# A change to a kernel

A Trainium2 kernel in raw Bass. Each change is traced through the code before it is run; then its result is given, and at the end why.

## The inputs

From the reference program:

~~~python
D_MODEL = 1024
BATCH = 1
SEQ = 256
DEPTH = 2
N_HEADS = 16
HEAD_DIM = D_MODEL // N_HEADS
MOBA_BLOCK = 256
MOBA_TOPK = 3
Q_CHUNK = 32
ROPE_THETA = 10000.0
RWKV_HEAD = 64
RWKV_HEADS = D_MODEL // RWKV_HEAD
DECAY_LORA = 64
AAA_LORA = 64
GATE_LORA = 128
LNX_EPS = 64e-5
D_FF = ((8 * D_MODEL // 3 + 127) // 128) * 128
CONV_WIDTH = 3
N_MIXERS = 2
N_ATTN_LAYERS = (DEPTH + N_MIXERS - 1) // N_MIXERS
N_RWKV_LAYERS = DEPTH // N_MIXERS
RMS_EPS = 1e-6
_first_inputs = first_inputs
_narrow_inputs = first_inputs
CHUNK = 64
Q_BLOCK = 128
MEM_LEN = 256
ROPE_THETA_2 = 500000.0
LN_EPS = 1e-5
DEEPNORM_ALPHA = (2.0 * DEPTH) ** 0.25
DEEPNORM_BETA = (8.0 * DEPTH) ** -0.25
DIFF_HEADS = 8
DIFF_HEAD_DIM = 64
DIFF_ROPE_DIM = DIFF_HEAD_DIM // 4
MLA_HEADS = 8
MLA_Q_RANK = 256
MLA_KV_RANK = 256
MLA_ROPE_DIM = 32
MLA_NOPE_DIM = 96
MLA_V_DIM = 128
IDX_HEADS = 16
IDX_DIM = 64
IDX_ROPE_DIM = IDX_DIM // 4
IDX_TOPK_MAX = 256
MEM_HEADS = 4
N_GROUPS = 4
EXPERTS_PER_GROUP = 4
def setup_inputs(seed=0):
    out = dict(first_inputs(seed))
    for name, value in second_inputs(seed + 1).items():
        if name != "x":
            out[name + "_2"] = value
    return out
def setup_inputs(seed=0):
    import zlib
    import numpy as np
    out = dict(_drawn_inputs(seed))
    spreads = {}
    factors = {'a_lambda_2': 8.0,
     'a_subln_g_2': 8.0,
     'b_q_norm_g_2': 8.0,
     'b_kv_norm_g_2': 8.0,
     'moe_b_group_2': 8.0,
     'moe_b_expert_2': 8.0}
    for name, (base, spread) in spreads.items():
        noise = np.random.default_rng([zlib.crc32(name.encode()), seed]).standard_normal(out[name].shape)
        drawn = base * np.exp(spread * noise) if base else spread * noise
        out[name] = jnp.asarray(drawn.astype(out[name].dtype))
    for name, factor in factors.items():
        out[name] = (out[name] * factor).astype(out[name].dtype)
    return out
~~~

## The kernel

This version passes the check below. Parts that the changes do not touch are left out, as marked.

~~~python
import math
from collections import namedtuple
from contextlib import ExitStack, contextmanager
import numpy as np
import concourse.bass as bass
from concourse import mybir
F32 = mybir.dt.float32
F32R = mybir.dt.float32r
I32 = mybir.dt.int32
ALU = mybir.AluOpType
ACT = mybir.ActivationFunctionType
AX = mybir.AxisListType.X
P = 128
SEQ = 256
D = 1024
T = SEQ // P
KD = D // P
# ... lines 18 to 24 left out
SLOTS_E = 64
# ... lines 26 to 29 left out
CHUNK = 64
NCH = SEQ // CHUNK
HEADS, HD = 16, 64
ALPHA = 4.0 ** 0.25
LN_EPS, RMS_EPS, LNX_EPS = 1e-5, 1e-6, 64e-5
# ... lines 35 to 55 left out
class Signal:
    def __init__(self, sem):
        self.sem, self.base, self.count = sem, 0, 0
    def up(self, step=1, runs=1):
        self.count += step * runs
        return self.sem
    def at(self, n):
        return self.base + n
def build_program(nc, d, out):
    with ExitStack() as ctx:
        def sb(name, shape, dt=F32):
            return ctx.enter_context(nc.sbuf_tensor(name, shape, dt))
        ring = sb("ring", [P, SLOTS, UNIT])
        h = sb("h", [P, T, D])
        xT = sb("xT", [P, KD, SEQ])
        rows = sb("rows", [P, 2, D])
        ident = sb("ident", [P, P])
        cols = sb("cols", [P, N_COLS])
        mask = sb("mask", [P, T, SEQ])
        cos0, sin0 = sb("cos0", [P, T, HD]), sb("sin0", [P, T, HD])
        cosd, sind = sb("cosd", [P, T, DIFF_ROPE]), sb("sind", [P, T, DIFF_ROPE])
        cosr, sinr = sb("cosr", [P, T, MLA_ROPE]), sb("sinr", [P, T, MLA_ROPE])
# ... lines 78 to 84 stand in the diff
        def open_part():
            space = ExitStack()
# ... lines 87 to 100 left out
        ps = ctx.enter_context(nc.psum_tensor("ps", [P, 8, 512], F32))
        def bank(b):
            return ps[:, b, :]
        def blk(i):
            return span(i, i + 1)
# ... lines 106 to 116 left out
        def sig(name):
            if name not in signals:
                signals[name] = Signal(ctx.enter_context(nc.semaphore(name)))
            return signals[name]
# ... lines 121 to 124 left out
        def link(eng, name, ins, step=1):
            s = sig(name)
            ins.then_inc(s.up(step), step)
            eng.wait_ge(s.sem, s.count)
# ... lines 129 to 163 left out
        def stream(block, n, ahead=None):
# ... lines 165 to 326 left out
        def norm_out(store):
            with new_block() as block:
                ms_ready, root, inv_ready, rows_in, done = sig("mean_square"), sig("row_root"), sig("inverse_ready"), sig("rows_loaded"), sig("rows_done")
                centred = sig("centred")
# ... lines 331 to 356 left out
        def transpose_all(pairs, scale=None):
# ... lines 358 to 417 left out
        def split_projection(block, j0, units, src, xs, ws, act_evac, dve_evac, act_first=None, act_between=None, dve_between=None, norm=None):
# ... lines 419 to 561 left out
        def project_features(src, dst, units=2, act_aside=None, dve_aside=None, norm=None):
# ... lines 563 to 745 left out
            def step(ins):
                link(dve, "dve_step", ins)
# ... lines 748 to 797 left out
        def ffn_stage(n_units, layer, norm, row_src=(), ahead=()):
# ... lines 799 to 802 left out
            with ExitStack() as space:
# ... lines 804 to 806 left out
                act_out = blk(0)[:, 0:1024].rearrange("p (b f s) -> p b f s", b=2, f=2)
# ... lines 808 to 820 left out
                with new_block() as block:
# ... lines 822 to 906 left out
                    def _(dve):
# ... lines 908 to 914 left out
                        for u in range(n_units + 1):
# ... lines 916 to 935 left out
                            if u < n_units:
# ... lines 937 to 940 left out
                                split_dve(dve, hids[1][:, b], act_out[:, b], hids[0][:, b]).then_inc(hid_ready.up(), 1)
# ... lines 942 to 959 left out
        def rwkv():
            BKs = span(3, 5).rearrange("p (m c w s) -> p m c w s", m=KD, c=NCH, w=2)
            UV = span(6, 8).rearrange("p (c g m v) -> p c g m v", c=NCH, g=2, m=KD)
            gT = fm(9)
            sgm, xx = fm(4), fm(0)
            kx, ax, rx = fm(8), fm(2), fm(5)
            pc = stat[:, 64:96].rearrange("p (m c) -> p m c", m=KD)
# ... lines 967 to 969 left out
            spare = tails[2]
            ARs = [tails[i].rearrange("p (m c w s) -> p m c w s", m=KD, c=NCH // 2, w=2) for i in (3, 0)]
# ... lines 972 to 977 left out
            cum, kk, scratch = fm(0), features(tails[2]), fm(3)
            gm = cos0.rearrange("p t f -> p (t f)")
            lmask = sin0.rearrange("p t f -> p (t f)")[:, 0:CHUNK]
            masks_in = sig("masks_loaded")
            spread = rows[0:HEADS, 0, :].rearrange("p (m f) -> p m f", m=KD)
            heads16 = rows[:, 1, 0:KD * HEADS].rearrange("p (m a) -> p m a", m=KD)
            reset = rows[:, 1, 256:512]
# ... lines 985 to 990 stand in the diff
                return by_chunk(x)[:, :, 2 * f:2 * f + 2, :]
            W_HID, A_HID, G_HID, W_OUT, A_OUT, G_OUT, K_OUT, R_OUT, V_OUT, LAST = 0, 1, 2, 3, 7, 11, 15, 19, 23, 27
            with new_block() as block:
                mix_ready, mm, evac = [sig(f"mix_ready_{x}") for x in "wagkrv"], sig("product_ready"), sig("act_evacuated")
                c_in, g2_in = sig("small_loaded"), sig("gate_lora_loaded")
# ... lines 996 to 998 left out
                exp_ready, exp_used = sig("exps_ready"), sig("exps_used")
                @block.vector
                def _(dve):
                    def step(ins):
                        link(dve, "dve_step", ins)
                    link(dve, "dve_step", dve.tensor_tensor(xx[:, :, 1:SEQ], xT[:, :, 0:SEQ - 1], xT[:, :, 1:SEQ], ALU.subtract))
                    link(dve, "dve_step", dve.tensor_scalar(xx[:, :, 0:1], xT[:, :, 0:1], -1.0, None, ALU.mult))
                    for n, x in enumerate("wagkrv"):
                        if x == "v":
                            dve.wait_ge(mm.sem, mm.at(A_HID + 1))
                        for k in range(KD):
                            dve.scalar_tensor_tensor(mixes[x][:, k, :], xx[:, k, :], col("mu", mu_of[x] * KD + k), xT[:, k, :], ALU.mult, ALU.add).then_inc(mix_ready[n].up(), 1)
                    dve.wait_ge(mix_ready[5].sem, mix_ready[5].at(KD))
                    dve.wait_ge(c_in.sem, c_in.at(64))
# ... lines 1013 to 1021 left out
                    dve.tensor_tensor(sgm, cum, sgm, ALU.subtract).then_inc(diff_ready.up(), 1)
                    dve.wait_ge(evac.sem, evac.at(K_OUT + 4))
                    for m in range(KD):
                        dve.tensor_scalar(kk[:, m, :], kx[:, m, :], col("k_k", m), None, ALU.mult).then_inc(kk_raw.up(), 1)
                    dve.wait_ge(kk_raw.sem, kk_raw.at(KD))
                    dve.scalar_tensor_tensor(kx, scratch, 1.0, kx, ALU.add, ALU.mult).then_inc(kx_ready.up(), 1)
                    dve.wait_ge(nrm.sem, nrm.at(1))
                    step(dve.tensor_scalar(root, root, 1e-12, None, ALU.max))
                    dve.reciprocal(rin, root).then_inc(inv_ready.up(), 1)
                    dve.wait_ge(evac.sem, evac.at(R_OUT + 4))
                    dve.wait_ge(kx_ready.sem, kx_ready.at(1))
                    for m in range(KD):
                        ins = dve.scalar_tensor_tensor(xT[:, m, :], rx[:, m, :], col("r_k", m), kx[:, m, :], ALU.mult, ALU.mult)
                    ins.then_inc(rk_ready.up(), 1)
# ... lines 1036 to 1042 stand in the diff
                    dve.tensor_tensor(ax, ax, cum, ALU.mult)
                    for n in range(4):
                        dve.wait_ge(wide_mm.sem, wide_mm.at(n + 1))
                        x = kk[:, 2 * n:2 * n + 2, :]
                        ins = dve.tensor_tensor(x, x, bank(4 + n).rearrange("p (m s) -> p m s", m=2), ALU.mult)
                    ins.then_inc(wide_used.up(), 1)
# ... lines 1049 to 1059 stand in the diff
                        return ring[:, (j0 + i) % SLOTS, 0:KD * COLS].rearrange("p (k n) -> p k n", k=KD)
                    lora = ring[:, j0 % SLOTS, 0:4096]
# ... lines 1062 to 1069 left out
                    def up(n, wo, hid):
                        for f in range(4):
                            pe.wait_ge(evac.sem, evac.at(n + f - 3))
                            for m in range(2):
                                c = (2 * f + m) * P
                                last = pe.matmul(bank((n + f) % 4)[:, m * SEQ:(m + 1) * SEQ], wo[:, c:c + P], hid, start=True, stop=True)
                            last.then_inc(mm.up(), 1)
# ... lines 1077 to 1104 left out
                    pe.wait_ge(c_in.sem, c_in.at(64))
# ... lines 1106 to 1116 left out
                    by_tokens(5, "v", V_OUT)
                    pe.wait_ge(rk_ready.sem, rk_ready.at(1))
# ... lines 1119 to 1125 stand in the diff
                @block.scalar
                def _(act):
                    act.dma_start(g2, d["w_lora"][:, 4096:5120]).then_inc(g2_in.up(16), 16)
                    for o, x in ((reset, d["reset"]), (heads16, d["heads16"]), (spread, d["spread"]), (pair, d["pair"])):
                        act.dma_start(o, x).then_inc(c_in.up(16), 16)
                    act.dma_start(gm, d["gmask"]).then_inc(masks_in.up(16), 16)
                    act.dma_start(lmask, d["lmask"]).then_inc(masks_in.up(16), 16)
# ... lines 1133 to 1137 left out
                    for n, dst, bias in ((W_OUT, sgm, "w0"), (A_OUT, ax, "a0")):
                        for f in range(4):
                            src = product(n + f)
                            for m in range(2):
                                k = 2 * f + m
                                ins = act.activation(dst[:, k, :], src[:, m * SEQ:(m + 1) * SEQ], ACT.Sigmoid, bias=col(bias, k))
                            ins.then_inc(evac.up(), 1)
                    def copy_features(dst, n, f):
                        act.copy(dst[:, 2 * f:2 * f + 2, :], product(n + f).rearrange("p (m s) -> p m s", m=2)).then_inc(evac.up(), 1)
# ... lines 1147 to 1155 stand in the diff
                    for f in range(4):
                        copy_features(kx, K_OUT, f)
                    act.wait_ge(kk_raw.sem, kk_raw.at(KD))
                    act.activation(xT[:], kk, ACT.Square).then_inc(sq.up(), 1)
# ... lines 1160 to 1162 left out
                    act.activation(root, bank(4)[0:HEADS, 0:SEQ], ACT.Sqrt).then_inc(nrm.up(), 1)
                    act.wait_ge(kx_ready.sem, kx_ready.at(1))
                    act.activation(scratch, cum, ACT.Exp, scale=DECAY).then_inc(exp_ready.up(), 1)
                    act.wait_ge(diff_ready.sem, diff_ready.at(1))
                    act.wait_ge(exp_ready.sem, exp_ready.at(1))
                    act.activation(cum, cum, ACT.Exp, scale=-DECAY).then_inc(exp_ready.up(), 1)
                    act.activation(sgm, sgm, ACT.Exp, scale=DECAY).then_inc(exp_ready.up(), 1)
# ... lines 1170 to 1197 stand in the diff
                return x.rearrange("p (m s) -> p m s", m=KD)
            def heads_of(q):
# ... lines 1200 to 1226 stand in the diff
                            last.then_inc(n["g_ready"].up(), 1)
                            if q == 0:
# ... lines 1229 to 1282 stand in the diff
                        if c:
                            wait(pe, "state_updated", c)
                            wait(pe, "values_done", c)
# ... lines 1286 to 1312 stand in the diff
                        if c:
                            z_turn(c - 1)
                        if ahead:
# ... lines 1316 to 1363 stand in the diff
                        act.wait_ge(sig("centred").sem, sig("centred").at(c + 1))
                        act.activation(W1, Y, ACT.Square).then_inc(sig("squares_ready").up(), 1)
# ... lines 1366 to 1455 stand in the diff
        memK, memV = fm(0), tok(1)
        def ln_cols(i):
# ... lines 1458 to 1462 left out
        def differential():
# ... lines 1464 to 1472 left out
            with new_block() as block:
# ... lines 1474 to 1479 left out
                def _(act):
                    act.activation(blk(2), blk(5), ACT.Square).then_inc(sq.up(), 1)
                    act.wait_ge(ms.sem, ms.at(1))
                    act.activation(stat[:, 16:32], stat[:, 0:16], ACT.Sqrt).then_inc(root.up(), 1)
                @block.vector
                def _(dve):
                    dve.wait_ge(sq.sem, sq.at(1))
                    link(dve, "dve_step", dve.tensor_reduce(stat[:, 0:16], blk(2).rearrange("p (a f) -> p a f", f=P), AX, ALU.add))
                    dve.tensor_scalar(stat[:, 0:16], stat[:, 0:16], 1.0 / P, LN_EPS, ALU.mult, ALU.add).then_inc(ms.up(), 1)
# ... lines 1489 to 1502 left out
        def mixture(layer, gain, shift, store=None):
# ... lines 1504 to 1537 left out
            act_out = blk(2)[:, 1024:2048].rearrange("p (b f s) -> p b f s", b=2, f=2)
# ... lines 1539 to 1549 left out
            with new_block() as block:
                got, mm, e_in, e_out = sig("small_loaded"), sig("product_ready"), sig("max_ready"), sig("exps_ready")
                chosen, placed, known, high = sig("experts_chosen"), sig("tokens_placed"), sig("overflow_known"), sig("tokens_high")
                low, from_act, from_dve = sig("tokens_low"), sig("x_from_act"), sig("x_from_dve")
# ... lines 1554 to 1558 left out
                first_out, x_act, x_dve, put_weighted, aside_done, aside_out, silu_done, hid_made, hid_turned, hid_ready, y_copied = (sig(f"{x}{layer}") for x in (
# ... lines 1560 to 1571 left out
                def at(i, u):
                    return i * EPG + u
# ... lines 1574 to 1596 left out
                def _(pe):
# ... lines 1598 to 1664 left out
                    def sparse():
# ... lines 1666 to 1672 left out
                        def gate_up(n):
# ... lines 1674 to 1677 left out
                            for k in range(KD):
                                if n == 0 and k % 2 == 0:
                                    copied = (x_act, x_dve)[k // 2 % 2]
# ... lines 1681 to 1685 left out
                        def scatter(e, done=None):
                            pe.wait_ge(aside_out.sem, aside_out.at(aside(e // 2 * 4)))
                            pe.wait_ge(y_split.sem, y_split.at(e + 1))
                            for t in range(T):
                                for n, y in enumerate((y_high, y_low)):
                                    for c in range(2):
                                        half = slice(c * SLOTS_E, (c + 1) * SLOTS_E)
# ... lines 1693 to 1812 left out
                    def step(ins):
                        link(dve, "dve_step", ins)
# ... lines 1815 to 2000 left out
                    def step(ins):
                        link(dve, "dve_step", ins)
# ... lines 2003 to 2194 left out
    before, upto = (s_ < t_).astype(f), (s_ <= t_).astype(f)
# ... lines 2196 to 2202 left out
        "pair": np.ascontiguousarray(onehot[0:P, 0:2]), "reset": np.tile((np.arange(SEQ) % CHUNK != 0).astype(f), (P, 1)),
# ... lines 2204 to 2243 left out
~~~

## The check

Each version is built for the chip and then run in the instruction-level simulator with its race detector on. The run must end, and the outputs must be finite and agree with the reference within bounds. A version can fail by a data race, a semaphore race, a deadlock, NaN or inf, wrong values, a read of memory that it has not written, or a refusal by the build. The simulator fills memory that was never written with NaN and refuses most reads of bytes that still belong to an earlier tile.

## Change 1, to the kernel above

~~~diff
--- before.py
+++ after.py
@@ -78,7 +78,7 @@
         stat = sb("stat", [P, 128])
         overflow = sb("overflow", [P, 1], I32)
         nlam = sb("nlam", [P, 1])
-        bonus = sb("bonus", [P, NCH, HEADS])
+        bonus = sb("bonus", [P, NCH, KD])
         posn = sb("posn", [P, T], I32)
         PARTS = (range(0, 3), range(3, 6), range(6, 10))
         parts, opened = [], [0]
@@ -985,6 +985,8 @@
             pair = rows[:, 1, 512:514]
             root = mask.rearrange("p t s -> p (t s)")[0:HEADS, 0:SEQ]
             rin = mask.rearrange("p t s -> p (t s)")[0:HEADS, SEQ:2 * SEQ]
+            def half(g):
+                return slice(64 * g, 64 * g + 64)
             def by_chunk(x):
                 return x.rearrange("p m (c s) -> p m c s", c=NCH)
             def two_chunks(x, f):
@@ -1036,7 +1038,8 @@
                     dve.wait_ge(exp_ready.sem, exp_ready.at(1))
                     dve.tensor_copy(pc, by_chunk(scratch)[:, :, :, CHUNK - 1])
                     for f in range(2):
-                        dve.tensor_tensor(ARs[f][:, :, :, 1, :], two_chunks(rx, f), two_chunks(scratch, f), ALU.mult)
+                        for g in range(2):
+                            dve.tensor_tensor(ARs[f][half(g), :, :, 1 - g, :], two_chunks(rx, f)[half(g)], two_chunks(scratch, f)[half(g)], ALU.mult)
                     dve.wait_ge(rk_ready.sem, rk_ready.at(1))
                     dve.wait_ge(exp_ready.sem, exp_ready.at(2))
                     dve.tensor_tensor(kx, kx, cum, ALU.mult)
@@ -1049,11 +1052,13 @@
                     dve.wait_ge(wide_used.sem, wide_used.at(1))
                     dve.wait_ge(exp_ready.sem, exp_ready.at(3))
                     for f in range(2):
-                        dve.scalar_tensor_tensor(ARs[f][:, :, :, 0, :], two_chunks(kk, f), -1.0, two_chunks(sgm, f), ALU.mult, ALU.mult).then_inc(exp_used.up(), 1)
-                    dve.wait_ge(exp_used.sem, exp_used.at(2))
-                    dve.tensor_tensor(BKs[:, :, :, 0, :], by_chunk(ax), by_chunk(kk), ALU.mult)
+                        for g in range(2):
+                            dve.scalar_tensor_tensor(ARs[f][half(g), :, :, g, :], two_chunks(kk, f)[half(g)], -1.0, two_chunks(sgm, f)[half(g)], ALU.mult, ALU.mult).then_inc(exp_used.up(), 1)
+                    dve.wait_ge(exp_used.sem, exp_used.at(4))
+                    for g in range(2):
+                        dve.tensor_tensor(BKs[half(g), :, :, g, :], by_chunk(ax)[half(g)], by_chunk(kk)[half(g)], ALU.mult)
                     dve.wait_ge(bonus_mm.sem, bonus_mm.at(1))
-                    dve.tensor_copy(bonus[64:128].rearrange("p c a -> p (c a)"), bank(4)[64:128, 0:NCH * HEADS])
+                    dve.tensor_copy(bonus[:].rearrange("p c m -> p (c m)"), bank(4)[:, 0:NCH * KD])
                 @block.tensor
                 def _(pe):
                     def unit(i):
@@ -1119,7 +1124,8 @@
                     pe.wait_ge(wide_used.sem, wide_used.at(1))
                     for c in range(NCH):
                         for m in range(KD):
-                            last = pe.matmul(bank(4)[64:128, c * HEADS + 2 * m:c * HEADS + 2 * m + 2], xT[:, m, c * CHUNK:(c + 1) * CHUNK], pair, start=True, stop=True)
+                            for g in range(2):
+                                last = pe.matmul(bank(4)[half(1 - g), c * KD + m:c * KD + m + 1], xT[half(g), m, c * CHUNK:(c + 1) * CHUNK], pair[half(g), g:g + 1], start=True, stop=True)
                     last.then_inc(bonus_mm.up(), 1)
                     by_tokens(6, "v", V_OUT + 2)
                 stream(block, 6)
@@ -1147,9 +1153,10 @@
                     def copy_values(u):
                         for t in range(T):
                             src = product(V_OUT + 2 * u + t)
-                            for half in range(2):
-                                o = UV[64:128, 2 * t + half, :, 4 * u:4 * u + 4, :].rearrange("p g m v -> p m g v")
-                                ins = act.copy(o, src[64 * half:64 * half + 64, :].rearrange("p (m g v) -> p m g v", m=4, g=2))
+                            for part in range(2):
+                                x = src[half(part), :].rearrange("p (m g v) -> p m g v", m=4, g=2)
+                                for g in range(2):
+                                    ins = act.copy(UV[half(1 - g), 2 * t + part, g, 4 * u:4 * u + 4, :], x[:, :, g, :])
                             ins.then_inc(evac.up(), 1)
                     for f in range(4):
                         copy_features(gT, G_OUT, f)
@@ -1170,28 +1177,37 @@
                     for f in range(2, 4):
                         copy_features(rx, R_OUT, f)
                     copy_values(0)
-                    act.wait_ge(exp_used.sem, exp_used.at(2))
-                    act.copy(BKs[:, :, :, 1, :], by_chunk(kx))
+                    act.wait_ge(exp_used.sem, exp_used.at(4))
+                    for g in range(2):
+                        act.copy(BKs[half(g), :, :, 1 - g, :], by_chunk(kx)[half(g)])
                     copy_values(1)
             G = [blk(i).rearrange("p (g m s) -> p g m s", g=2, m=KD) for i in range(2)]
             BKt = blk(2)[:, 0:1024].rearrange("p (m s) -> p m s", m=KD)
-            NT = [blk(5)[:, i * 1024:(i + 1) * 1024].rearrange("p (m w s) -> p m w s", m=KD, w=2) for i in range(2)]
-            X = [spare[:, i * 512:i * 512 + 512].rearrange("p (m s) -> p m s", m=KD) for i in range(2)]
+            Y, Z, W1 = blk(2)[:, 1024:1536], blk(8)[:, 0:512], blk(8)[:, 512:1024]
+            SUB = CHUNK // 2
+            N0 = blk(5)[:, 0:512].rearrange("p (m s) -> p m s", m=KD)
+            NT = [blk(5)[:, i * 512:(i + 1) * 512].rearrange("p (m w s) -> p m w s", m=KD, w=2) for i in (1, 2)]
+            LOW = blk(5)[:, 1536:1792].rearrange("p (m s) -> p m s", m=KD)
+            X = [spare[:, i * 256:i * 256 + 256].rearrange("p (m s) -> p m s", m=KD) for i in range(2)]
             R = spare[:, 1024:1536].rearrange("p (m v) -> p m v", m=KD)
             XF = spare[:, 1536:2048].rearrange("p (m s) -> p m s", m=KD)
-            Y = blk(2)[64:128, 1024:2048]
-            Z = blk(8)[64:128, 0:1024]
-            W1 = blk(8)[64:128, 1024:2048]
             ST = mask.rearrange("p t s -> p (t s)").rearrange("p (m v) -> p m v", m=KD)
-            POWERS = 5
+            gms = [gm, rows[:, 0, 512:640]]
+            eye = sin0.rearrange("p t f -> p (t f)")[:, CHUNK:CHUNK + SUB]
+            lnx = [rows[:, i, 0:512] for i in range(2)]
+            POWERS = 4
             GROUP = KD // 2
             VY, NT_BANK, X_BANK, M_BANK, STEP_BANK = 0, 2, 4, 6, 7
             def BK(m, c):
                 return BKs[:, m, c, :, :].rearrange("p w s -> p (w s)")
             def AR(m, c):
                 return ARs[c // 2][:, m, c % 2, :, :].rearrange("p w s -> p (w s)")
-            def half(g):
-                return slice(64 * g, 64 * g + 64)
+            def sub(g, b):
+                return slice(64 * g + SUB * b, 64 * g + SUB * (b + 1))
+            def half_cols(b):
+                return slice(SUB * b, SUB * (b + 1))
+            def before(c, g):
+                return G[c % 2][:, g, :, half(g)]
             def pairs(q):
                 return slice(GROUP * q, GROUP * (q + 1))
             def by_pair(x):
@@ -1200,27 +1216,38 @@
                 return [(m, m % GROUP, g) for m in range(GROUP * q, GROUP * (q + 1)) for g in range(2)]
             ALL = heads_of(0) + heads_of(1)
             def nt_out(q):
-                return bank(NT_BANK + q).rearrange("p (m w s) -> p m w s", m=GROUP, w=2)
+                return bank(NT_BANK + q)[:, 0:GROUP * 2 * SUB].rearrange("p (m w s) -> p m w s", m=GROUP, w=2)
             def x_out(q):
-                return bank(X_BANK + q)[:, 0:GROUP * 64].rearrange("p (m s) -> p m s", m=GROUP)
+                return bank(X_BANK + q)[:, 0:GROUP * SUB].rearrange("p (m s) -> p m s", m=GROUP)
+            def low_out(q):
+                return bank(X_BANK + q)[:, GROUP * SUB:2 * GROUP * SUB].rearrange("p (m s) -> p m s", m=GROUP)
+            def inv_out(q):
+                return bank(X_BANK + q)[:, 256:256 + GROUP * CHUNK].rearrange("p (m s) -> p m s", m=GROUP)
             with new_block() as block:
                 c_in = sig("small_loaded")
-                n = {x: sig(x) for x in ("bk_turned", "bk_copied", "g_ready", "g_masked", "m_ready", "an_begun", "at_begun", "x_begun",
+                n = {x: sig(x) for x in ("bk_turned", "bk_copied", "g_ready", "g_masked", "m_ready", "an_begun", "x_begun",
                                          "values_done", "rhs_ready", "rhs_copied0", "rhs_copied1", "u_ready", "u_copied", "y_ready",
-                                         "state_ready", "state_updated", "y_copied", "z_ready", "z_turned", "z_gated")}
+                                         "state_ready", "state_updated", "y_copied", "z_ready", "z_turned", "z_gated", "masks_made")}
                 powers_ready, powers_copied, x_ready, x_added = ([sig(x + str(q)) for q in range(2)] for x in ("powers_ready", "powers_copied", "x_ready", "x_added"))
+                low_ready, inv_made, act_out, dve_out = sig("product_ready"), sig("inverse_ready"), sig("act_evacuated"), sig("dve_evacuated")
+                def low_copied(c, q):
+                    return act_out.at(4 * c + q + 1)
+                def inverse_copied(c):
+                    return (act_out, act_out.at(4 * c + 4)), (dve_out, dve_out.at(2 * c + 2))
                 def wait(eng, name, count):
                     eng.wait_ge(n[name].sem, n[name].at(count))
                 @block.sync
                 def _(sp):
-                    sp.dma_start(rows[:, 0, :], d["lnx_w"].rearrange("(o f) -> o f", o=1).broadcast_to([P, D])).then_inc(c_in.up(16), 16)
-                    sp.dma_start(rows[:, 1, :], d["lnx_b"].rearrange("(o f) -> o f", o=1).broadcast_to([P, D])).then_inc(c_in.up(16), 16)
+                    for i, x in enumerate((d["lnx_w"], d["lnx_b"])):
+                        by_half = x.rearrange("(o m g v) -> o g m v", o=1, m=KD, g=2)
+                        for g in range(2):
+                            sp.dma_start(by_pair(lnx[i])[half(1 - g)], by_half[:, g].broadcast_to([64, KD, HD])).then_inc(c_in.up(16), 16)
                 @block.tensor
                 def _(pe):
                     def products(c):
-                        for q in range(2):
-                            if c:
-                                pe.wait_ge(x_added[q].sem, x_added[q].at(POWERS * c))
+                        if c:
+                            for copied, count in inverse_copied(c - 1):
+                                pe.wait_ge(copied.sem, count)
                         for q in range(2):
                             for m, i, g in heads_of(q):
                                 last = pe.matmul(bank(NT_BANK + 2 * g + q)[:, i * P:(i + 1) * P], BK(m, c)[half(g)], AR(m, c)[half(g)], start=True, stop=True)
@@ -1229,54 +1256,75 @@
                                 if c >= 3:
                                     wait(pe, "z_gated", c - 2)
                                 for m, i, g in ALL:
-                                    last = pe.matmul(bank(M_BANK)[half(g), m * 64:(m + 1) * 64], ARs[c // 2][half(g), m, c % 2, 0, :], BKs[half(g), m, c, 0, :], start=True, stop=True)
+                                    last = pe.matmul(bank(M_BANK)[half(g), m * 64:(m + 1) * 64], ARs[c // 2][half(g), m, c % 2, g, :], BKs[half(g), m, c, g, :], start=True, stop=True)
                                 last.then_inc(n["m_ready"].up(), 1)
+                    def operands(c, j, m, g, b):
+                        r = sub(g, b)
+                        if j:
+                            return [NT[j % 2][r, m, w, :] for w in range(2)]
+                        x = [N0[r, m, half_cols(b)], before(c, g)[r, m, half_cols(b)]]
+                        return x if b else x[::-1]
                     def power(c, j, q):
                         if j == 0:
-                            wait(pe, "at_begun", 2 * c + q + 1)
                             wait(pe, "an_begun", 2 * c + q + 1)
+                            wait(pe, "g_masked", 4 * c + 2 * q + 2)
                         else:
-                            pe.wait_ge(powers_copied[q].sem, powers_copied[q].at(POWERS * c + j))
-                        nt, x = NT[j % 2], X[j % 2]
+                            pe.wait_ge(powers_copied[q].sem, powers_copied[q].at((POWERS) * c + j))
+                        tiles = [(m, m % GROUP, g, b) for m in range(GROUP * q, GROUP * (q + 1)) for g in range(2) for b in range(2)]
                         if j < POWERS:
-                            for m in range(GROUP * q, GROUP * (q + 1)):
-                                i = m % GROUP
-                                for w in range(2 if j < POWERS - 1 else 1):
-                                    for g in range(2):
-                                        last = pe.matmul(nt_out(q)[half(g), i, w, :], nt[half(g), m, 1 - w, :], nt[half(g), m, w, :], start=True, stop=True)
+                            for w in range(2 if j < POWERS - 1 else 1):
+                                for m, i, g, b in tiles:
+                                    x = operands(c, j, m, g, b)
+                                    last = pe.matmul(nt_out(q)[sub(g, b), i, w, :], x[1 - w], x[w], start=True, stop=True)
                             last.then_inc(powers_ready[q].up(), 1)
                         if j:
                             if j == 1:
-                                wait(pe, "x_begun", 2 * c + q + 1)
+                                wait(pe, "x_begun", c + 1)
                             else:
                                 pe.wait_ge(x_added[q].sem, x_added[q].at(POWERS * c + j - 1))
-                            for m, i, g in heads_of(q):
-                                last = pe.matmul(x_out(q)[half(g), i, :], nt[half(g), m, 0, :], x[half(g), m, :], start=True, stop=True)
+                            for m, i, g, b in tiles:
+                                last = pe.matmul(x_out(q)[sub(g, b), i, :], NT[j % 2][sub(g, b), m, 0, :], X[j % 2][sub(g, b), m, :], start=True, stop=True)
                             last.then_inc(x_ready[q].up(), 1)
+                    def low(c, q):
+                        pe.wait_ge(x_added[q].sem, x_added[q].at(POWERS * (c + 1)))
+                        for m, i, g in heads_of(q):
+                            last = pe.matmul(low_out(q)[sub(g, 1), i, :], before(c, g)[sub(g, 0), m, half_cols(1)], XF[sub(g, 0), m, half_cols(1)], start=True, stop=True)
+                        last.then_inc(low_ready.up(), 1)
+                    def inverse(c, q):
+                        if c == 0:
+                            wait(pe, "masks_made", 2)
+                        pe.wait_ge(act_out.sem, low_copied(c, q))
+                        for m, i, g in heads_of(q):
+                            pe.matmul(inv_out(q)[sub(g, 0), i, half_cols(0)], XF[sub(g, 0), m, half_cols(1)], eye[sub(g, 0), :], start=True, stop=True)
+                            last = pe.matmul(inv_out(q)[sub(g, 0), i, half_cols(1)], LOW[sub(g, 1), m, :], XF[sub(g, 1), m, half_cols(1)], start=True, stop=True)
+                        last.then_inc(inv_made.up(), 1)
                     def values(c):
                         if c:
                             wait(pe, "y_copied", 2 * c)
-                        for g in range(2):
-                            for m in range(KD):
-                                last = pe.matmul(bank(VY + g)[:, m * 64:(m + 1) * 64], G[c % 2][64:128, g, m, :], UV[64:128, c, g, m, :],
+                        for m in range(KD):
+                            for g in range(2):
+                                last = pe.matmul(bank(VY + g)[:, m * 64:(m + 1) * 64], G[c % 2][half(1 - g), g, m, :], UV[half(1 - g), c, g, m, :],
                                                  start=(m == 0), stop=False, skip_group_check=True)
                         last.then_inc((n["values_done"] if c else n["rhs_ready"]).up(), 1)
                     def z_turn(c):
                         wait(pe, "z_ready", c + 1)
-                        for m in range(KD):
-                            last = pe.transpose(bank(M_BANK)[:, m * CHUNK:(m + 1) * CHUNK], Z[:, m * P:(m + 1) * P], ident[64:128, 64:128])
+                        for m, i, g in ALL:
+                            last = pe.matmul(bank(M_BANK)[half(g), m * CHUNK:(m + 1) * CHUNK], Z[half(1 - g), m * HD:(m + 1) * HD], ident[half(1 - g), half(1 - g)], start=True, stop=True)
                         last.then_inc(n["z_turned"].up(), 1)
+                    def last_power(c):
+                        for q in range(2):
+                            power(c, POWERS, q)
+                        values(c)
+                        for q in range(2):
+                            low(c, q)
                     products(0)
                     for j in range(POWERS):
                         for q in range(2):
                             power(0, j, q)
-                    wait(pe, "g_masked", 4)
-                    values(0)
-                    for q in range(2):
-                        power(0, POWERS, q)
+                    last_power(0)
                     for c in range(NCH):
                         ahead = c + 1 < NCH
-                        for m in range(KD):
+                        for m in range(KD if ahead else 0):
                             last = pe.transpose(bank(NT_BANK + m // 4)[:, (m % 4) * P:(m % 4 + 1) * P], BK(m, c), ident[:])
                             if m % 4 == 3:
                                 last.then_inc(n["bk_turned"].up(), 1)
@@ -1286,27 +1334,29 @@
                             for m, i, g in ALL:
                                 last = pe.matmul(bank(VY + g)[:, m * 64:(m + 1) * 64], AR(m, c)[half(g)], ST[half(g), m, :], start=False, stop=False, skip_group_check=True)
                             last.then_inc(n["rhs_ready"].up(), 1)
-                        wait(pe, "bk_copied", 2 * c + 2)
+                        for q in range(2):
+                            inverse(c, q)
                         if ahead:
+                            wait(pe, "bk_copied", 2 * c + 2)
                             products(c + 1)
                         for g in range(2):
                             wait(pe, f"rhs_copied{g}", c + 1)
-                            pe.wait_ge(x_added[g].sem, x_added[g].at(POWERS * (c + 1)))
+                        for copied, count in inverse_copied(c):
+                            pe.wait_ge(copied.sem, count)
                         for m, i, g in ALL:
                             last = pe.matmul(bank(STEP_BANK)[half(g), m * 64:(m + 1) * 64], XF[half(g), m, :], R[half(g), m, :], start=True, stop=True)
                         last.then_inc(n["u_ready"].up(), 1)
                         if ahead:
                             power(c + 1, 0, 0)
                         wait(pe, "u_copied", 2 * c + 2)
-                        for g in range(2):
-                            for m in range(KD):
-                                last = pe.matmul(bank(VY + g)[64:128, m * 64:(m + 1) * 64], G[c % 2][0:64, g, m, 64:128], UV[0:64, c, g, m, :],
-                                                 start=False, stop=(m == KD - 1), skip_group_check=True)
+                        for m, i, g in ALL:
+                            last = pe.matmul(bank(VY + g)[half(1 - g), m * 64:(m + 1) * 64], G[c % 2][half(g), g, m, half(1 - g)], UV[half(g), c, g, m, :],
+                                             start=False, stop=(m == KD - 1), skip_group_check=True)
                         last.then_inc(n["y_ready"].up(), 1)
-                        for m, i, g in ALL:
-                            last = pe.matmul(bank(STEP_BANK)[half(g), m * 64:(m + 1) * 64], BKt[:, m, half(g)], UV[:, c, g, m, :], start=True, stop=True)
-                        last.then_inc(n["state_ready"].up(), 1)
                         if ahead:
+                            for m, i, g in ALL:
+                                last = pe.matmul(bank(STEP_BANK)[half(g), m * 64:(m + 1) * 64], BKt[:, m, half(g)], UV[:, c, g, m, :], start=True, stop=True)
+                            last.then_inc(n["state_ready"].up(), 1)
                             power(c + 1, 0, 1)
                             power(c + 1, 1, 0)
                             power(c + 1, 1, 1)
@@ -1316,48 +1366,55 @@
                             for j in range(2, POWERS):
                                 for q in range(2):
                                     power(c + 1, j, q)
-                            values(c + 1)
-                            for q in range(2):
-                                power(c + 1, POWERS, q)
+                            last_power(c + 1)
                     wait(pe, "z_gated", NCH - 1)
                     z_turn(NCH - 1)
                 @block.scalar
                 def _(act):
-                    def begin_at(c, q):
-                        if c == NCH:
-                            return
-                        wait(act, "g_masked", 4 * c + 2 * q + 2)
-                        for g in range(2):
-                            ins = act.copy(NT[0][half(g), pairs(q), 1, :], G[c % 2][0:64, g, pairs(q), 0:64])
-                        ins.then_inc(n["at_begun"].up(), 1)
                     def copy_powers(c, j, q):
                         if c == NCH:
                             return
                         act.wait_ge(powers_ready[q].sem, powers_ready[q].at(POWERS * c + j + 1))
                         w = slice(0, 2) if j < POWERS - 1 else slice(0, 1)
                         act.copy(NT[(j + 1) % 2][:, pairs(q), w, :], nt_out(q)[:, :, w, :]).then_inc(powers_copied[q].up(), 1)
-                    for q in range(2):
-                        begin_at(0, q)
+                    def copy_low(c):
+                        if c == NCH:
+                            return
+                        for q in range(2):
+                            act.wait_ge(low_ready.sem, low_ready.at(2 * c + q + 1))
+                            for g in range(2):
+                                ins = act.copy(LOW[sub(g, 1), pairs(q), :], low_out(q)[sub(g, 1)])
+                            ins.then_inc(act_out.up(), 1)
+                    act.wait_ge(masks_in.sem, masks_in.count)
+                    for f in range(2):
+                        ins = act.copy(gms[1][:, half(1 - f)], gm[:, half(f)])
+                    ins.then_inc(n["masks_made"].up(), 1)
+                    for g in range(2):
+                        for b in range(2):
+                            ins = act.copy(eye[sub(g, b), :], ident[sub(g, b), sub(g, b)])
+                    ins.then_inc(n["masks_made"].up(), 1)
                     for j in range(POWERS):
                         for q in range(2):
                             copy_powers(0, j, q)
+                    copy_low(0)
                     for c in range(NCH):
-                        for f in range(2):
+                        for f in range(2 if c + 1 < NCH else 0):
                             wait(act, "bk_turned", 2 * c + f + 1)
                             act.copy(BKt[:, 4 * f:4 * f + 4, :], bank(NT_BANK + f).rearrange("p (m s) -> p m s", m=4)).then_inc(n["bk_copied"].up(), 1)
                         wait(act, "rhs_ready", c + 1)
                         act.copy(R[half(0)], by_pair(bank(VY)[0:64, :])).then_inc(n["rhs_copied0"].up(), 1)
-                        begin_at(c + 1, 0)
+                        for q in range(2):
+                            act.wait_ge(inv_made.sem, inv_made.at(2 * c + q + 1))
+                            act.copy(XF[sub(0, 0), pairs(q), :], inv_out(q)[sub(0, 0)]).then_inc(act_out.up(), 1)
                         wait(act, "u_ready", c + 1)
                         for g in range(2):
-                            act.copy(UV[0:64, c, g, :, :], by_pair(bank(STEP_BANK)[half(g), :])).then_inc(n["u_copied"].up(), 1)
-                        begin_at(c + 1, 1)
+                            act.copy(UV[half(g), c, g, :, :], by_pair(bank(STEP_BANK)[half(g), :])).then_inc(n["u_copied"].up(), 1)
                         copy_powers(c + 1, 0, 0)
                         wait(act, "y_ready", c + 1)
                         if c:
                             wait(act, "z_ready", c)
                         for g in range(2):
-                            act.copy(Y.rearrange("p (m g v) -> p m g v", m=KD, g=2)[:, :, g, :], by_pair(bank(VY + g)[64:128, :])).then_inc(n["y_copied"].up(), 1)
+                            act.copy(by_pair(Y)[half(1 - g)], by_pair(bank(VY + g)[half(1 - g), :])).then_inc(n["y_copied"].up(), 1)
                         copy_powers(c + 1, 0, 1)
                         copy_powers(c + 1, 1, 0)
                         copy_powers(c + 1, 1, 1)
@@ -1366,90 +1423,95 @@
                         copy_powers(c + 1, 2, 0)
                         copy_powers(c + 1, 2, 1)
                         copy_powers(c + 1, 3, 0)
+                        copy_powers(c + 1, 3, 1)
                         act.wait_ge(sig("mean_square").sem, sig("mean_square").at(c + 1))
-                        act.activation(stat[64:128, 32:48], stat[64:128, 16:32], ACT.Sqrt).then_inc(sig("row_root").up(), 1)
-                        copy_powers(c + 1, 3, 1)
-                        copy_powers(c + 1, 4, 0)
-                        copy_powers(c + 1, 4, 1)
+                        act.activation(stat[:, 32:40], stat[:, 16:24], ACT.Sqrt).then_inc(sig("row_root").up(), 1)
+                        copy_low(c + 1)
                 @block.vector
                 def _(dve):
                     def step(ins):
                         link(dve, "dve_step", ins)
                     def by_head(s):
-                        return s.rearrange("p (a o) -> p a o", o=1).broadcast_to([64, HEADS, HD])
-                    def rows3(x):
-                        return x.rearrange("p (a v) -> p a v", a=HEADS)
-                    sm = stat[64:128, 0:16]
-                    wide_g = gm.rearrange("p (o s) -> p o s", o=1).broadcast_to([P, 4, P])
+                        return s.rearrange("p (a o) -> p a o", o=1).broadcast_to([P, KD, HD])
+                    sm = stat[:, 0:8]
+                    wide_g = [x.rearrange("p (o s) -> p o s", o=1).broadcast_to([P, 4, P]) for x in gms]
                     wide_l = lmask.rearrange("p (o s) -> p o s", o=1).broadcast_to([P, GROUP, CHUNK])
-                    wide_i = ident[0:64, 0:64].rearrange("p (o s) -> p o s", o=1).broadcast_to([64, GROUP, 64])
+                    wide_i = eye.rearrange("p (o s) -> p o s", o=1).broadcast_to([P, KD, SUB])
                     def begin(c):
                         for q in range(2):
                             wait(dve, "g_ready", 2 * c + q + 1)
                             for g in range(2):
-                                dve.tensor_tensor(G[c % 2][:, g, pairs(q), :], bank(NT_BANK + 2 * g + q).rearrange("p (m s) -> p m s", m=GROUP), wide_g, ALU.mult).then_inc(n["g_masked"].up(), 1)
+                                dve.tensor_tensor(G[c % 2][:, g, pairs(q), :], bank(NT_BANK + 2 * g + q).rearrange("p (m s) -> p m s", m=GROUP), wide_g[g], ALU.mult).then_inc(n["g_masked"].up(), 1)
                             if q == 0:
                                 wait(dve, "m_ready", c + 1)
-                            dve.tensor_tensor(NT[0][:, pairs(q), 0, :], by_pair(bank(M_BANK))[:, pairs(q), :], wide_l, ALU.mult).then_inc(n["an_begun"].up(), 1)
-                        for q in range(2):
-                            wait(dve, "g_masked", 4 * c + 2 * q + 2)
-                            for g in range(2):
-                                ins = dve.tensor_tensor(X[1][half(g), pairs(q), :], G[c % 2][0:64, g, pairs(q), 0:64], wide_i, ALU.add)
-                            ins.then_inc(n["x_begun"].up(), 1)
+                            dve.tensor_tensor(N0[:, pairs(q), :], by_pair(bank(M_BANK))[:, pairs(q), :], wide_l, ALU.mult).then_inc(n["an_begun"].up(), 1)
+                        wait(dve, "g_masked", 4 * c + 4)
+                        wait(dve, "an_begun", 2 * c + 2)
+                        for g in range(2):
+                            for b in range(2):
+                                x = before(c, g) if b else N0
+                                ins = dve.tensor_tensor(X[1][sub(g, b)], x[sub(g, b), :, half_cols(b)], wide_i[sub(g, b)], ALU.add)
+                        ins.then_inc(n["x_begun"].up(), 1)
                     def add_x(c, j, q):
                         if c == NCH:
                             return
                         dve.wait_ge(x_ready[q].sem, x_ready[q].at(POWERS * c + j))
-                        o = (XF if j == POWERS else X[(j + 1) % 2])[:, pairs(q), :]
+                        o = XF[:, pairs(q), half_cols(1)] if j == POWERS else X[(j + 1) % 2][:, pairs(q), :]
                         dve.tensor_tensor(o, X[j % 2][:, pairs(q), :], x_out(q), ALU.add).then_inc(x_added[q].up(), 1)
                     def gate(c):
                         wait(dve, "z_turned", c + 1)
                         dve.tensor_tensor(xT[:, :, c * CHUNK:(c + 1) * CHUNK], by_pair(bank(M_BANK)), gT[:, :, c * CHUNK:(c + 1) * CHUNK], ALU.mult).then_inc(n["z_gated"].up(), 1)
+                    for g in range(2):
+                        ins = dve.memset(XF[sub(g, 1), :, half_cols(0)], 0.0)
+                    step(ins)
                     dve.wait_ge(masks_in.sem, masks_in.count)
+                    wait(dve, "masks_made", 2)
                     begin(0)
                     for j in range(1, POWERS + 1):
                         for q in range(2):
                             add_x(0, j, q)
-                    dve.wait_ge(c_in.sem, c_in.at(32))
+                    dve.wait_ge(c_in.sem, c_in.at(64))
                     for c in range(NCH):
                         wait(dve, "rhs_ready", c + 1)
-                        dve.tensor_copy(R[half(1)], by_pair(bank(VY + 1)[0:64, :])).then_inc(n["rhs_copied1"].up(), 1)
+                        dve.tensor_copy(R[half(1)], by_pair(bank(VY + 1)[half(1), :])).then_inc(n["rhs_copied1"].up(), 1)
+                        for q in range(2):
+                            dve.wait_ge(inv_made.sem, inv_made.at(2 * c + q + 1))
+                            dve.tensor_copy(XF[sub(1, 0), pairs(q), :], inv_out(q)[sub(1, 0)]).then_inc(dve_out.up(), 1)
                         if c + 1 < NCH:
                             begin(c + 1)
-                        wait(dve, "state_ready", c + 1)
-                        new = by_pair(bank(STEP_BANK))
-                        decay = pc[:, :, c:c + 1].broadcast_to([P, KD, HD])
-                        if c:
-                            step(dve.tensor_tensor(ST, ST, new, ALU.add))
-                        dve.tensor_tensor(ST, ST if c else new, decay, ALU.mult).then_inc(n["state_updated"].up(), 1)
+                            wait(dve, "state_ready", c + 1)
+                            new = by_pair(bank(STEP_BANK))
+                            decay = pc[:, :, c:c + 1].broadcast_to([P, KD, HD])
+                            if c:
+                                step(dve.tensor_tensor(ST, ST, new, ALU.add))
+                            dve.tensor_tensor(ST, ST if c else new, decay, ALU.mult).then_inc(n["state_updated"].up(), 1)
                         wait(dve, "y_copied", 2 * c + 2)
-                        step(dve.tensor_reduce(sm, rows3(Y), AX, ALU.add))
+                        step(dve.tensor_reduce(sm, by_pair(Y), AX, ALU.add))
                         add_x(c + 1, 1, 0)
                         step(dve.tensor_scalar(sm, sm, 1.0 / HD, None, ALU.mult))
                         add_x(c + 1, 1, 1)
-                        dve.tensor_tensor(rows3(Y), rows3(Y), by_head(sm), ALU.subtract).then_inc(sig("centred").up(), 1)
+                        dve.tensor_tensor(by_pair(Y), by_pair(Y), by_head(sm), ALU.subtract).then_inc(sig("centred").up(), 1)
                         if c:
                             gate(c - 1)
                         add_x(c + 1, 2, 0)
+                        add_x(c + 1, 2, 1)
                         dve.wait_ge(sig("squares_ready").sem, sig("squares_ready").at(c + 1))
-                        step(dve.tensor_reduce(sm, rows3(W1), AX, ALU.add))
-                        add_x(c + 1, 2, 1)
-                        dve.tensor_scalar(stat[64:128, 16:32], sm, 1.0 / HD, LNX_EPS, ALU.mult, ALU.add).then_inc(sig("mean_square").up(), 1)
+                        step(dve.tensor_reduce(sm, by_pair(W1), AX, ALU.add))
                         add_x(c + 1, 3, 0)
+                        dve.tensor_scalar(stat[:, 16:24], sm, 1.0 / HD, LNX_EPS, ALU.mult, ALU.add).then_inc(sig("mean_square").up(), 1)
+                        add_x(c + 1, 3, 1)
                         for g in range(2):
-                            w = bonus[64:128, c, g:HEADS:2].rearrange("p (m o) -> p m o", o=1).broadcast_to([64, KD, HD])
-                            ins = dve.tensor_tensor(W1.rearrange("p (m g v) -> p m g v", m=KD, g=2)[:, :, g, :], UV[64:128, c, g, :, :], w, ALU.mult)
+                            r = half(1 - g)
+                            w = bonus[r, c, :].rearrange("p (m o) -> p m o", o=1).broadcast_to([64, KD, HD])
+                            ins = dve.tensor_tensor(by_pair(W1)[r], UV[r, c, g, :, :], w, ALU.mult)
                         step(ins)
-                        add_x(c + 1, 3, 1)
-                        step(dve.tensor_tensor(W1, W1, rows[64:128, 1, :], ALU.add))
                         add_x(c + 1, 4, 0)
+                        add_x(c + 1, 4, 1)
+                        step(dve.tensor_tensor(W1, W1, lnx[1], ALU.add))
                         dve.wait_ge(sig("row_root").sem, sig("row_root").at(c + 1))
-                        step(dve.reciprocal(stat[64:128, 48:64], stat[64:128, 32:48]))
-                        add_x(c + 1, 4, 1)
-                        step(dve.tensor_tensor(rows3(Y), rows3(Y), by_head(stat[64:128, 48:64]), ALU.mult))
-                        add_x(c + 1, 5, 0)
-                        add_x(c + 1, 5, 1)
-                        step(dve.tensor_tensor(Y, Y, rows[64:128, 0, :], ALU.mult))
+                        step(dve.reciprocal(stat[:, 48:56], stat[:, 32:40]))
+                        step(dve.tensor_tensor(by_pair(Y), by_pair(Y), by_head(stat[:, 48:56]), ALU.mult))
+                        step(dve.tensor_tensor(Y, Y, lnx[0], ALU.mult))
                         dve.tensor_tensor(Z, Y, W1, ALU.add).then_inc(n["z_ready"].up(), 1)
                     gate(NCH - 1)
             project(2, residual=1.0, loads_due=3)
~~~

### Trace

1. Hunks in order.
- `bonus` becomes [P, NCH, KD].
- `half(g)` moves up.
- The `ARs` writes split by `g`, with A in slot `g` and R in slot `1 - g`. `exp_used` rises 4 times and `BKs` is written per `g`.
- The bonus matmuls go to `bank(4)[half(1 - g)]` with K=64.
- `copy_values` puts v on `half(1 - g)`, and the ACT `BKs` copy is split.
- Layouts change for `Y`, `Z`, `W1`, `N0`, `NT`, `LOW`, `X`, `gms`, `eye`, `lnx`. `POWERS` is 4.
- New PSUM views are `low_out` and `inv_out` in banks 4 and 5. Reused signals are `product_ready`, `inverse_ready`, `act_evacuated`, `dve_evacuated`; `masks_made` is new.
- `lnx` comes from four DMAs.
- PE gains `operands`, `low`, `inverse`, `last_power`, and `z_turn` becomes matmuls. The last chunk drops the BK transposes and the state update.
- ACT gains `copy_low`, the masks and half of the inverse copy. DVE gets the zero memset, the other half of that copy and 8-wide statistics.

2. Is the swapped layout consistent? For g=1, `BKs[half(g), :, :, g, :]` puts b in slot 1 and k in slot 0, so G partitions 64:128 are b, matching u at `UV[half(g)]` and v at `UV[half(1 - g)]`. A columns are `half(g)`, so rhs lands on `half(g)` of bank VY+g and y on `half(1 - g)`. `R[half(1)]` copies `bank(VY + 1)[half(1), :]`, which agrees. `BKt[:, m, half(g)]` against `UV[:, c, g, m, :]` uses one row order. `gms[1]` swaps the mask's column halves. That its row halves are alike rests on the `gmask` lines left out.

3. Is the block inverse right? For b=0, `operands` at j=0 gives [before, N0], and X starts as N0 + I. Output w=0 is N0^T·before, that is before², and NT^T·X multiplies X by N². For b=1 the roles swap. j=1..4 apply powers 2, 4, 8, 16, enough for size 32. X[1] is read at j=1, X[0] at j=4, and the result goes to `XF[:, pairs(q), half_cols(1)]`. `low` forms B01^T·X0^T, and `inverse` gives X0 B01 X1 in columns 32:64 and X0 through `eye` in 0:32. The memset supplies the zero block. The algebra closes.

4. Counts. ACT raises `act_out` 1,2 in `copy_low(0)`, 3,4 in trip 0's inverse copies, then 5,6. `low_copied(1, 0)` is 5 and `inverse_copied(0)` is 4. DVE's count is 2c+2: 2 at c=0, 8 at c=3. `x_added` rises 4 per chunk per q, and `POWERS * (c + 1)` agrees. `c_in` gets 4×16 = 64, and the wait is 64. `exp_used` 4 matches both printed waits. `state_updated` ends at 3, and the last wait is for c=3.

5. Can it deadlock? At trip c, ACT does the `copy_powers(c + 1, 0, 0)` copy before waiting on `y_ready`. PE's `power(c + 1, 1, 0)` needs only that copy and `x_begun`. DVE's `add_x(c + 1, 2, q)` stands after `gate(c - 1)`, and PE issues `z_turn(c - 1)` before j=2. ACT's `mean_square` wait follows copy (3,1); that needs `power(3, 1)`, which needs `add_x(2, 1)`, done earlier. DVE reaches `mean_square` after `add_x(3, 0)`, needing copy (2,0), also earlier. `copy_low(c + 1)` follows `mean_square`, and DVE needs nothing from it before finishing trip c. At c=3 the skipped calls leave no wait behind. No cycle.

6. Operands. Each new DVE pair of SBUF inputs starts on one quadrant: `x[sub(g, b)]` with `wide_i[sub(g, b)]`, `UV[r]` with `w` on `r`, `ax` with `kk` on `half(g)`. The new matmul operands start at 0/32/64/96 with K of 32 or 64. `eye` is sin0 columns 64:96, beside `lmask` at 0:64. `gms[1]` is row columns 512:640, clear of `lnx` at 0:512. `masks_made` 2 guards DVE and PE before the first read. Space only shrinks.

7. Cross-engine PSUM. Bank 4+q holds g=1 of G, then x_out, low and inv. `power` j=1 waits `x_begun`, issued after `g_masked` 4c+4; `low` waits `x_added`; `inverse` waits `low_copied`; `products` waits both inverse copies. ACT reads `inv_out(q)[sub(0, 0)]` (quadrant 0) while DVE reads `[sub(1, 0)]` (quadrant 2), which the Trainium skill's PSUM page allows within one bank.

8. PE against PE. That page also says two TensorE writes from different row tiles into one bank and quadrant collide, and that software must synchronise them.
- `power` reads `sub(g, b)` and writes `sub(g, b)`: one row tile per quadrant.
- `low` reads `sub(g, 0)` and writes `sub(g, 1)`, after the `x_added` wait has drained the x_out writes.
- `values` uses `half(1 - g)` alone in bank VY+g. ST uses `half(g)` in that bank after `wait(pe, "values_done", c)`, a PE wait on PE's own product, which serves exactly this ordering.
- `z_turn` reads `half(1 - g)` and writes `half(g)` of bank 6. The M products use row `half(g)` there, but the `an_begun` and `z_gated` waits separate them.
- Bonus: one row tile per quadrant.

9. `inverse` remains. At c=0, q=0, m=0, g=0 the first matmul takes `XF[sub(g, 0), m, half_cols(1)]`, row tile 0, and writes `inv_out(q)[sub(g, 0), i, half_cols(0)]`: bank 4, quadrant 0, columns 256:288. The next takes `LOW[sub(g, 1), m, :]`, row tile 32, and writes `inv_out(q)[sub(g, 0), i, half_cols(1)]`: bank 4, quadrant 0, columns 288:320. Is there a wait between them? None: `wait_ge` on `low_copied` stands before the loop, and only `last` increments. For g=1 the pair is row tiles 64 and 96 into quadrant 2. It repeats for m=1..3, for q=1 in bank 5, and for every c.

10. Does queue order close it? The tensor-engine page says matmuls on different row groups run concurrently, about 4 ns apart, though they start and end in program order. So both can write bank 4, quadrant 0 together. Disjoint columns do not help, because the collision is by bank and quadrant. Nothing printed orders the pair.

11. Weighing. Layout, algebra, counts, waits and operand starts close. The one open place is the pair in `inverse`, met first at `inverse(0, 0)` on every schedule. A detector that follows row tiles by bank should report a PSUM conflict there. The doubt is whether it judges such PE pairs by bank or only by overlapping bytes; by bytes the version would pass. The forecast is a data race.

Verdict before the run: it fails with a data race (chance of passing: 40 in 100).

### Result

The version failed with a data race.

~~~text
PsumBankConflict: PSUM bank conflict (core 0): PE WRITE(ps) and the earlier PE WRITE(ps) both use PSUM bank 4, partitions 0-31, and nothing orders them: the earlier instruction is PE instruction #2684 and engine PE is only synchronized with PE instructions through #2667. PSUM collision: two Tensor Engine matmuls from different row tiles (stationary operands at SBUF partitions 0 and 32, tiling mode 32x32) write the same PSUM bank quadrant (partitions 0-31 and 0-31) without ordering. The PE array runs different row tiles of one tiling mode concurrently; on trn2 this is NRT error 1004 (PSUM_COLLISION) at 4 or more fp32 columns per matmul and silently wrong sums at 1-2 columns.
Prior Instruction I-4914 :  PE Matmult wait:S[act_evacuated]>=62 out=[dt.float32@ps_set+2304:[[4096, 32], [1, 32]]] in=[dt.float32@sin0_set+64:[[128, 32], [1, 32]], dt.float32@ring_set+11808:[[24576, 32], [1, 32]]] start_tensor_calc=True stop_tensor_calc=True tile_size=(32, 32) tile_position=(0, 0) 
Current Instruction I-4915 :  PE Matmult out=[dt.float32@ps_set+2336:[[4096, 32], [1, 32]]] in=[dt.float32@ring_set+798240:[[24576, 32], [1, 32]], dt.float32@arena1_7_set+202240:[[6144, 32], [1, 32]]] start_tensor_calc=True stop_tensor_calc=True tile_size=(32, 32) tile_position=(32, 0) 
~~~

## Trying a fix

Step 9 found this pair in `inverse`: I-4914 uses row tile 0 (`eye`), I-4915 row tile 32 (`LOW`), both on bank 4, partitions 0-31. The `eye` products need an ordered place; in `low` they precede the existing `low_ready`, `low_copied` chain, without a new signal.

~~~diff
--- before.py
+++ after.py
@@ -1287,14 +1287,14 @@
                             last.then_inc(x_ready[q].up(), 1)
                     def low(c, q):
+                        if c == 0:
+                            wait(pe, "masks_made", 2)
                         pe.wait_ge(x_added[q].sem, x_added[q].at(POWERS * (c + 1)))
                         for m, i, g in heads_of(q):
+                            pe.matmul(inv_out(q)[sub(g, 0), i, half_cols(0)], XF[sub(g, 0), m, half_cols(1)], eye[sub(g, 0), :], start=True, stop=True)
                             last = pe.matmul(low_out(q)[sub(g, 1), i, :], before(c, g)[sub(g, 0), m, half_cols(1)], XF[sub(g, 0), m, half_cols(1)], start=True, stop=True)
                         last.then_inc(low_ready.up(), 1)
                     def inverse(c, q):
-                        if c == 0:
-                            wait(pe, "masks_made", 2)
                         pe.wait_ge(act_out.sem, low_copied(c, q))
                         for m, i, g in heads_of(q):
-                            pe.matmul(inv_out(q)[sub(g, 0), i, half_cols(0)], XF[sub(g, 0), m, half_cols(1)], eye[sub(g, 0), :], start=True, stop=True)
                             last = pe.matmul(inv_out(q)[sub(g, 0), i, half_cols(1)], LOW[sub(g, 1), m, :], XF[sub(g, 1), m, half_cols(1)], start=True, stop=True)
                         last.then_inc(inv_made.up(), 1)
~~~

In `low`, row tiles 0 and 64 write separate quadrants: `eye` products 0 and 2, low products 1 and 3. ACT copies `LOW` after `low_ready`, and `inverse` waits for that copy, so its row tiles 32 and 96 come later. Banks 4 and 5 have no other writer in between, and `x_added` drains their earlier reads. No count changes. The remaining risk is a second fault after the first `inverse`, which this stop hid. Chance of passing: 82 in 100.

The patched version passed the check.

The run confirms the forecast; the patched version was not run on a chip. It cures the fault: `low_ready`, ACT's copy and the `low_copied` wait now stand between the two row tiles. It gives up nothing of the change. The moved `masks_made` wait adds no order that matters, since ACT makes the masks before its power copies. `inverse` was the one printed place to mend. The moved wait was not tested alone.

## Why change 1 failed

The rule, from the message and the PSUM page alike: different row tiles of one tiling mode must not write one bank and quadrant unordered, even in disjoint columns. The matmuls into `x_out` keep one row tile to a quadrant before and after the change; the pair came with the new `inv_out`.

A chip would be harmed: at 32 fp32 columns the PSUM page reports error 1004, measured from 4 columns up.

The trace in hindsight. The forecast of a data race was right. Step 9 decided it, naming the very pair with its bank, quadrant and columns; step 10 gave the reason. The result settles step 11's doubt: the detector judges such PE pairs, from different row tiles of one tiling mode, by bank and quadrant, not by overlapping bytes.

Step 5 overstates one link, "which needs `add_x(2, 1)`". In `power` at j=3 the `powers_ready` increment is issued before that call waits on `x_added`, so copy (3,1) does not need `add_x(2, 1)`; it needs `add_x(2, 0)`, through `power(c + 1, 3, 0)` ahead of it on PE. The absence of a cycle stands.

Recounted and true: step 4's `low_copied(1, 0)` = 5 and `inverse_copied(0)` = 4, and DVE counts 2 and 8. Step 2's mask row halves rested on left-out `gmask` lines.

To carry over. When a change splits matmuls into row tiles, list for each PSUM bank and 32-partition quadrant the row tiles of one tiling mode that write it, and look for a wait that covers the earlier write between writes from different row tiles, even where the columns are disjoint.
